# A change to a kernel

A Trainium2 kernel in raw Bass. Each change is traced through the code before it is run; then its result is given, and at the end why.

## The inputs

From the reference program:

~~~python
D_MODEL = 1024
BATCH = 1
SEQ = 1024
DEPTH = 2
CHUNK = 64
Q_BLOCK = 128
EPS = 1e-6
A_HEADS = D_MODEL // 128
A_HEAD_DIM = 64
A_V_DIM = 2 * A_HEAD_DIM
B_HEAD_DIM = 64
B_Q_HEADS = D_MODEL // B_HEAD_DIM
B_KV_HEADS = 4
B_GROUP = B_Q_HEADS // B_KV_HEADS
WINDOW = 128
WINDOW_CHUNKS = WINDOW // CHUNK
D_FF = 4 * D_MODEL
N_A = (DEPTH + 1) // 2
N_B = DEPTH - N_A
kernel_name = "yoco_diffattn_swa_sink_alibi_trunk"
_drawn_inputs = setup_inputs
def setup_inputs(seed: int = 0) -> dict:
    key = jax.random.key(seed)
    ks = jax.random.split(key, 24)
    f32 = jnp.float32
    res_scale = (2.0 * DEPTH) ** -0.5
    def nrm(k, shape, scale):
        return jax.random.normal(k, shape, f32) * scale
    def gain(k, shape):
        return 1.0 + 0.05 * jax.random.normal(k, shape, f32)
    a_qkv_out = 2 * A_HEADS * 2 * A_HEAD_DIM + A_HEADS * A_V_DIM
    return {
        "x": jax.random.normal(ks[0], (BATCH, SEQ, D_MODEL), f32),
        "attn_norm_g": gain(ks[1], (DEPTH, D_MODEL)),
        "mlp_norm_g": gain(ks[2], (DEPTH, D_MODEL)),
        "a_w_qkv": nrm(ks[3], (N_A, D_MODEL, a_qkv_out), D_MODEL ** -0.5),
        "a_q_norm_g": gain(ks[4], (N_A, A_HEAD_DIM)),
        "a_k_norm_g": gain(ks[5], (N_A, A_HEAD_DIM)),
        "a_lambda_q1": nrm(ks[6], (N_A, A_HEAD_DIM), 0.1),
        "a_lambda_k1": nrm(ks[7], (N_A, A_HEAD_DIM), 0.1),
        "a_lambda_q2": nrm(ks[8], (N_A, A_HEAD_DIM), 0.1),
        "a_lambda_k2": nrm(ks[9], (N_A, A_HEAD_DIM), 0.1),
        "a_subln_g": gain(ks[10], (N_A, A_V_DIM)),
        "a_w_o": nrm(ks[11], (N_A, A_HEADS * A_V_DIM, D_MODEL), (A_HEADS * A_V_DIM) ** -0.5 * res_scale),
        "kv_norm_g": gain(ks[12], (D_MODEL,)),
        "w_kv": nrm(ks[13], (D_MODEL, 2 * B_KV_HEADS * B_HEAD_DIM), D_MODEL ** -0.5),
        "kv_k_norm_g": gain(ks[14], (B_HEAD_DIM,)),
        "b_w_q": nrm(ks[15], (N_B, D_MODEL, B_Q_HEADS * B_HEAD_DIM), D_MODEL ** -0.5),
        "b_q_norm_g": gain(ks[16], (N_B, B_HEAD_DIM)),
        "b_sinks": nrm(ks[17], (N_B, B_Q_HEADS), 1.0),
        "b_w_o": nrm(ks[18], (N_B, B_Q_HEADS * B_HEAD_DIM, D_MODEL), (B_Q_HEADS * B_HEAD_DIM) ** -0.5 * res_scale),
        "mlp_w_up": nrm(ks[19], (DEPTH, D_MODEL, D_FF), D_MODEL ** -0.5),
        "mlp_w_down": nrm(ks[20], (DEPTH, D_FF, D_MODEL), D_FF ** -0.5 * res_scale),
    }
def setup_inputs(seed=0):
    import zlib
    import numpy as np
    out = dict(_drawn_inputs(seed))
    spreads = {}
    factors = {'a_q_norm_g': 3.183,
     'a_k_norm_g': 2.784,
     'a_lambda_q1': 5.37,
     'a_lambda_k2': 8.0,
     'kv_norm_g': 7.11,
     'kv_k_norm_g': 8.0,
     'b_q_norm_g': 8.0,
     'b_sinks': 8.0}
    for name, (base, spread) in spreads.items():
        noise = np.random.default_rng([zlib.crc32(name.encode()), seed]).standard_normal(out[name].shape)
        drawn = base * np.exp(spread * noise) if base else spread * noise
        out[name] = __import__('jax').numpy.asarray(drawn.astype(out[name].dtype))
    for name, factor in factors.items():
        out[name] = (out[name] * factor).astype(out[name].dtype)
    return out
~~~

## The kernel

This version passes the check below. Parts that the changes do not touch are left out, as marked.

~~~python
from contextlib import ExitStack
import concourse.bass as bass
import numpy as np
from concourse import mybir
ALU = mybir.AluOpType
ACT = mybir.ActivationFunctionType
F32 = mybir.dt.float32
F32R = mybir.dt.float32r
I32 = mybir.dt.int32
AX_X = mybir.AxisListType.X
P = 128
D = 1024
S = 1024
KC = D // P
NB = S // P
HALF = S // 2
NH = D // P
HD = 64
KVH = 4
GRP = D // HD // KVH
CH = 64
FF = 4 * D
# ... lines 23 to 92 left out
def trunk(nc, io):
    ctx = ExitStack()
    with ctx:
        def sb(name, shape, dt=F32, scope=ctx):
            return scope.enter_context(nc.sbuf_tensor(name, shape, dt))
        def sem(name):
            return ctx.enter_context(nc.semaphore(name))
# ... lines 100 to 132 left out
        x_tok1 = sb("x_tok1", [P, 4, D], F32, scope)
# ... lines 134 to 147 left out
        x_tok = [sb("x_tok0", [P, 4, D], F32, scope)]
# ... lines 149 to 151 left out
        x_tok.append(x_tok1)
# ... lines 153 to 170 left out
        qTb_lo = [sb(f"qTb_lo{i}", [P, 2, P], F32R, scope) for i in range(2)]
        wTb_hi = sb("wTb_hi", [P, 2, HALF], F32R, scope)
        wTb_lo = sb("wTb_lo", [P, 2, HALF], F32R, scope)
        scope.close()
        a_hi = sb("a_hi", [P, KC, S], F32R)
        a_lo = sb("a_lo", [P, KC, S], F32R)
        scope = ExitStack()
        dist_a = sb("dist_a", [P, S], F32, scope)
        p1 = sb("p1", [P, S], F32, scope)
        wa_hi = sb("wa_hi", [P, KC, 3 * P], F32R, scope)
        wa_lo = sb("wa_lo", [P, KC, 3 * P], F32R, scope)
        wa_raw = [sb(f"wa_raw{i}", [P, 2, 3, P], F32, scope) for i in range(4)]
        qk2 = sb("qk2", [P, 4, 2 * P], F32, scope)
        oraw = sb("oraw", [P, NB, P], F32, scope)
        sq_a = sb("sq_a", [P, 2 * P], F32, scope)
        rstd_qk = [sb(f"rstd_qk{i}", [P, 8], F32, scope) for i in range(2)]
        rstd_o = sb("rstd_o", [P, NB], F32, scope)
        oss = sb("oss", [P, NB], F32, scope)
        ssum = [sb(f"ssum{i}", [P, 2, NB], F32, scope) for i in range(2)]
        s0sq = sb("s0sq", [P, NB], F32, scope)
        mx_a = [sb(f"mx_a{i}", [P, 2], F32, scope) for i in range(2)]
        nm_a = [sb(f"nm_a{i}", [P, 2], F32, scope) for i in range(2)]
        rcp_a = sb("rcp_a", [P, 1], F32, scope)
        coef_a = sb("coef_a", [P, 1], F32, scope)
        scope.close()
        scope = ExitStack()
        qraw_b = [sb(f"qraw_b{i}", [P, 256], F32, scope) for i in range(4)]
        osb = [sb(f"osb{i}", [P, GRP, HD], F32, scope) for i in range(2)]
        sq_b = sb("sq_b", [P, 256], F32, scope)
        dist_b = sb("dist_b", [P, 256], F32, scope)
        wb_raw = sb("wb_raw", [P, KC, 256], F32, scope)
        wo_b = sb("wo_b", [P, 3, 2, HALF], F32R, scope)
        wb_hi = sb("wb_hi", [P, KC, 256], F32R, scope)
        wb_lo = sb("wb_lo", [P, KC, 256], F32R, scope)
        osum = sb("osum", [P, GRP, HD], F32, scope)
        stat_k = sb("stat_k", [P, NB * KVH], F32, scope)
        chain_k = sb("chain_k", [P, NB * KVH], F32, scope)
        chain_b = [sb(f"chain_b{i}", [P, GRP], F32, scope) for i in range(4)]
        rstd_k = sb("rstd_k", [P, NB, KVH], F32, scope)
        rstd_q = [sb(f"rstd_q{i}", [P, GRP], F32, scope) for i in range(4)]
        mx_b = sb("mx_b", [P, GRP], F32, scope)
        nm_b = [sb(f"nm_b{i}", [P, GRP], F32, scope) for i in range(2)]
        esin_b = [sb(f"esin_b{i}", [P, GRP], F32, scope) for i in range(2)]
        es_b = [sb(f"es_b{i}", [P, GRP], F32, scope) for i in range(2)]
        sm_b = [sb(f"sm_b{i}", [P, GRP], F32, scope) for i in range(2)]
        den_b = sb("den_b", [P, GRP], F32, scope)
        rc_b = sb("rc_b", [P, GRP], F32, scope)
        pad_b = sb("pad_b", [P, 176], F32, scope)
        bias_b = sb("bias_b", [P, GRP, 256], F32, scope)
        scope.close()
        scope = ExitStack()
        skip_j0 = sb("skip_j0", [P, S], F32, scope)
        x_junk = [sb("x_junk0", [P, D], F32, scope)]
        skip_j1 = sb("skip_j1", [P, 10 * S], F32, scope)
        x_junk.append(sb("x_junk1", [P, D], F32, scope))
        scope.close()
        scope = ExitStack()
        skip_a = sb("skip_a", [P, 8 * S], F32, scope)
        p1s = [p1, sb("p1_last", [P, S], F32, scope)]
        scope.close()
        w_quad = [sb(f"w_quad{i}", [P, 2, 4, 256], F32) for i in range(2)]
        w_op = sb("w_op", [P, 7, 2, HALF], F32R)
        w_sum = [sb(f"w_sum{i}", [P, 4, P], F32) for i in range(2)]
        ss = sb("ss", [P, S], F32)
        w_raw = [w_quad[1][:, i, :, :].rearrange("p k (a n) -> p (k a) n", n=P) for i in range(2)]
        w_hi = [w_op[:, i, :, :].rearrange("p a (k n) -> p (a k) n", n=P) for i in (2, 0, 5)]
        w_lo = [w_op[:, i, :, :].rearrange("p a (k n) -> p (a k) n", n=P) for i in (3, 1, 6)]
        w_first = [w_op[:, i, :, :].rearrange("p a (k n) -> p (a k) n", n=P) for i in (3, 5)]
        def panel_parts(seg, i):
            return w_first if seg and i == 0 else (w_hi[i % 3], w_lo[i % 3])
        oT = xT
        head_out = [oT[:, KC - 1, :].rearrange("p (b n) -> p b n", n=P), oraw[:, :, :]]
        score = [ctx.enter_context(nc.psum_tensor(f"score{i}", [P, 2 * HALF], F32)) for i in range(2)]
        proj = ctx.enter_context(nc.psum_tensor("proj", [P, HALF], F32))
        trb = [ctx.enter_context(nc.psum_tensor(f"trb{i}", [P, HALF], F32)) for i in range(2)]
        pv = ctx.enter_context(nc.psum_tensor("pv", [P, HALF], F32))
        bank = [[score[i][:, HALF * h:HALF * (h + 1)] for h in range(2)] for i in range(2)]
        wo_bank = [[bank[0], bank[1], [proj[:, :], pv[:, :]]],
                   [[proj[:, :], bank[0][1]], bank[1], [bank[0][0], pv[:, :]]]]
        x_dram = nc.dram_tensor("xT_dram", [P, KC, S], F32, kind="Internal").ap()
# ... lines 251 to 256 stand in the diff
        x_stored = [sem(f"x_stored{i}") for i in range(4)]
        row_stats, gain_in = sem("row_stats"), sem("gain_in")
        wa_in = [sem(f"wa_in{i}") for i in range(4)]
        wa_hi_done, wa_lo_done, wa_read = sem("wa_hi_done"), sem("wa_lo_done"), sem("wa_read")
        qkv_ready, qkv_free, qkv_copied, sq_done, red_done = (
            sem("qkv_ready"), sem("qkv_free"), sem("qkv_copied"), sem("sq_done"), sem("red_done"))
        qk_rstd, qk_normed, pair_hi, kT_done = sem("qk_rstd"), sem("qk_normed"), sem("pair_hi"), sem("kT_done")
        scores_ready, score_max, nm_ready, exp_done, mixed = (
            sem("scores_ready"), sem("score_max"), sem("nm_ready"), sem("exp_done"), sem("mixed"))
        tr_ready, tr_free = sem("tr_ready"), [sem(f"tr_free{i}") for i in range(2)]
        wT_hi_done, pv_ready, pv_free, o_squared, v_first_read = (
            sem("wT_hi_done"), sem("pv_ready"), sem("pv_free"), sem("o_squared"), sem("v_first_read"))
        o_rstd, o_normed = sem("o_rstd"), sem("o_normed")
        o_split_hi, o_split, o_early_hi = sem("o_split_hi"), sem("o_split"), sem("o_early_hi")
        w_in = [sem(f"w_in{i}") for i in range(2)]
        w_hi_done, w_lo_done, panel_half = sem("w_hi_done"), sem("w_lo_done"), sem("panel_half")
        quad_in, xs_ready, h_ready = [sem(f"quad_in{i}") for i in range(2)], sem("xs_ready"), sem("h_ready")
        x_sq, ss_added, x_summed = sem("x_sq"), sem("ss_added"), sem("x_summed")
        wo_half = sem("wo_half")
        x_parked = [sem(f"x_parked{i}") for i in range(2)]
        op_hi, op_split = sem("op_hi"), sem("op_split")
        wq_in = [sem(f"wq_in{i}") for i in range(2)]
        wq_summed, wop_hi, wop_split, prod = sem("wq_summed"), sem("wop_hi"), sem("wop_split"), sem("prod")
        u_copied, u_added, u_relu, u_sq = sem("u_copied"), sem("u_added"), sem("u_relu"), sem("u_sq")
        u_scaled, u_summed = sem("u_scaled"), sem("u_summed")
        u_first, u_stored = [sem(f"u_first{i}") for i in range(2)], [sem(f"u_stored{i}") for i in range(2)]
        raw_in = [sem(f"raw_in{i}") for i in range(14)]
        xT_in = [sem(f"xT_in{i}") for i in range(KC)]
        y_added, x_kept, b_hi_done, b_split = sem("y_added"), sem("x_kept"), sem("b_hi_done"), sem("b_split")
        ss_sum, r2_diag, r2_made = sem("ss_sum"), sem("r2_diag"), sem("r2_made")
        wb_in, wb_hi_done, wb_lo_done = sem("wb_in"), sem("wb_hi_done"), sem("wb_lo_done")
        pb_ready, pb_free, sqb_done, redb_done = sem("pb_ready"), sem("pb_free"), sem("sqb_done"), sem("redb_done")
        vb_hi_done, rstdb, qb_normed, kn_ready = sem("vb_hi_done"), sem("rstdb"), sem("qb_normed"), sem("kn_ready")
        bm_ready, bm_free = [sem(f"bm_ready{i}") for i in range(2)], [sem(f"bm_free{i}") for i in range(2)]
        bm_hi = [sem(f"bm_hi{i}") for i in range(2)]
        qt_ready, qt_hi, qt_free = sem("qt_ready"), sem("qt_hi"), sem("qt_free")
        sb_ready, sb_max, nmb_ready, expb_done = sem("sb_ready"), sem("sb_max"), sem("nmb_ready"), sem("expb_done")
        pvb_ready, pvb_free, ot_ready, ot_free = sem("pvb_ready"), sem("pvb_free"), sem("ot_ready"), sem("ot_free")
        biasb_ready, pz, osb_ready, sums_read = sem("biasb_ready"), sem("pz"), sem("osb_ready"), sem("sums_read")
        out_tr, out_staged = sem("out_tr"), sem("out_staged")
        dve_passed, act_passed = sem("dve_passed"), sem("act_passed")
        out_done = [sem(f"out_done{i}") for i in range(2)]
        block = ctx.enter_context(nc.Block())
        def chunk_of(t, c, half):
            cols = slice(HALF * half, HALF * (half + 1))
            if isinstance(c, int):
                return t[:, c, cols]
            return t[:, bass.ds(c, 1), cols].rearrange("p a n -> p (a n)")
        def one(t, c):
            return t[:, c:c + 1] if isinstance(c, int) else t[:, bass.ds(c, 1)]
        def run_heads(eng, head, last_head=None, first_head=None):
            if first_head:
                first_head()
            else:
                head(-1, 1, False, False, True, True)
            head(0, 0, True, False, True, True)
            with eng.Fori(0, 2) as i:
                head(2 * i + 1, 1, True, True, True, True)
                head(2 * i + 2, 0, True, True, True, True)
            head(NH - 3, 1, True, True, True, True)
            head(NH - 2, 0, True, True, True, False)
            if last_head:
                last_head()
            else:
                head(NH - 1, 1, True, True, False, False)
        def uses_a(h, attn, tail, qkv):
            if isinstance(h, int) and h == -1:
                k = 18
            elif isinstance(h, int) and h == 0:
                k = 3
            else:
                k = -1
            plan, _ = plan_a(k, attn, tail, qkv)
            return {key: (n % 2, h * 9 + n // 2, h * 18 + n) for key, n in plan.items()}
        def quarter(pair, i, j):
            return w_quad[pair % 2][:, j, :, P * i:P * (i + 1)]
        def w_full(pair, kind):
            if kind in ("S1", "S2"):
                return w_sum[0 if kind == "S1" else 1][:, :, :]
            return quarter(pair, *{"A11": (0, 0), "A12": (0, 1), "S4": (0, 1), "S3": (1, 0), "A22": (1, 1)}[kind])
# ... lines 337 to 345 left out
            slot, v = divmod(h, 2)
            return (xop01, xop23)[v][:, slot, :, part, :]
        def products(seg, n, kind):
            return OPS * seg + product(n, kind) + 1
        def y_count(seg, n, which):
            return 7 * NU * seg + 7 * (n - NU) + ("P1", "P6", "P2", "P7", "P5", "P4", "P3").index(which) + 1
        TILE = {(0, 0): 0, (0, 1): 4, (1, 0): 3, (1, 1): 6}
        T1, T2, T4 = 1, 2, 5
        def halves_of(i):
            return (1, 0) if i == KC - 1 else (0, 1)
        def square_tile(n):
            return st[n // 2 % 2][:, n % 2, :]
        FINAL = ((0, 0, "P2"), (1, 1, "P5"), (1, 0, "P4"), (0, 1, "P3"))
        def rsqrt_guess(dve, out, vec, n):
            v, sh = vec[:, 0:n], chain_s[:, 0:n]
            dve.drain()
            dve.tensor_scalar(sh, v.bitcast(I32), 1, None, ALU.logical_shift_right)
            dve.drain()
            return dve.tensor_scalar(out.bitcast(I32), sh, -1.0, float(0x5F3759DF), ALU.mult, ALU.add)
        def rsqrt_steps(eng, out, vec, t, n):
            v, t, half_v = vec[:, 0:n], t[:, 0, 0:n], t[:, 1, 0:n]
            for i in range(3):
                if i:
                    eng.drain()
                eng.tensor_tensor(t, out, out, ALU.mult)
                if i == 0:
                    eng.tensor_scalar(half_v, v, -0.5, None, ALU.mult)
                eng.drain()
                eng.tensor_tensor(t, t, half_v, ALU.mult)
                eng.drain()
                eng.tensor_scalar(t, t, 1.5, None, ALU.add)
                eng.drain()
                last = eng.tensor_tensor(out, out, t, ALU.mult)
            return last
        def rsqrt_steps_dve(dve, out, vec, t, n):
            v, t = vec[:, 0:n], t[:, 0, 0:n]
            for i in range(3):
                if i:
                    dve.drain()
                dve.scalar_tensor_tensor(out=t, in0=v, scalar=-0.5, in1=out, op0=ALU.mult, op1=ALU.mult)
                dve.drain()
                dve.tensor_tensor(t, t, out, ALU.mult)
                dve.drain()
                last = dve.scalar_tensor_tensor(out=out, in0=t, scalar=1.5, in1=out, op0=ALU.add, op1=ALU.mult)
            return last
        def pair_of(s, par):
            if s == 1:
                return par, slice(6 * P, 8 * P)
            return 1 - par, slice((s - 3) * P, (s - 1) * P)
        def proj_bank(n):
            return pv if n < 2 * NB + 4 and n % 2 == 0 else proj
        def wa_rows(part, pair, even):
            if even and pair == 0:
                return wa_even[:, part, :, :]
            return (wa_hi, wa_lo)[part][:, 2 * pair:2 * pair + 2, :]
        def wb_rows(part, k, job):
            if job % 2 and k < 6:
                return wo_b[:, k // 2, part, 256 * (k % 2):256 * (k % 2 + 1)]
            return (wb_hi, wb_lo)[part][:, k, :]
        def x_bank(n):
            if n < KC:
                return bank[n % 2][n // 2 % 2]
            return bank[0][n % 2]
        def qkv_bank(h, s):
            if isinstance(h, int) and h < 0 and s in (2, 3):
                return bank[1][s - 2]
            return pv if isinstance(h, int) and h < 0 and s % 2 == 0 else proj
        def score_cols(j, lo):
            first = HALF * (j % 2) + 256 * (j // 2)
            return score[0][:, first + lo:first + 256]
        def uses_b(g, lag, proj_on, which):
            if isinstance(g, int) and g == 0:
                plan, _ = plan_b(0, 0, list(which), False)
                return plan
            plan, _ = plan_b(-2, -2, list(which), True)
            return {k: g * (9 if k[0] == "k" or k[-1] == 0 else 8) + n for k, n in plan.items()}
        last_uses = {("lag", 0, i): ((140 + i) % 2, (140 + i) // 2, 140 + i) for i in range(2)}
        last_uses.update({("o", i): ((142 + i) % 2, (142 + i) // 2, 142 + i) for i in range(2)})
        @block.sync
        def _(sp):
# ... lines 426 to 436 stand in the diff
            for i, src in enumerate((io["a_q_norm_g"][0], io["a_k_norm_g"][0], io["b_q_norm_g"][0], io["kv_k_norm_g"])):
                for half in range(2):
                    small.append((heads64[HD * half:HD * (half + 1), i:i + 1], src.rearrange("(p a) -> p a", a=1)))
            small.append((gsub[:, :], io["a_subln_g"][0].rearrange("(p a) -> p a", a=1)))
            for i, name in enumerate(("a_lambda_q1", "a_lambda_k1", "a_lambda_q2", "a_lambda_k2")):
                small.append((lam_in[:, i:i + 1], io[name][0].rearrange("(p a) -> p a", a=1)))
            small.append((sink_col[:, :], io["b_sinks"][0].rearrange("(p a) -> p a", a=1)))
            assert len(small) == CONSTS
            wqkv = io["a_w_qkv"][0].rearrange("(k p) (t n) -> p k t n", p=P, t=3)
            def load_wa(hq, i):
                for t in range(3):
                    sp.dma_start(wa_raw[i][:, :, t, :],
# ... lines 449 to 455 stand in the diff
                sp.dma_start(x_dram[:, n % KC:n % KC + 2, HALF * (n // KC):HALF * (n // KC + 1)],
                             x_stage[n // 2 % 4][:, :, :]).then_inc(x_stored[n // 2 % 4], 16)
                for dst, src in small[3 * (n // 2):3 * (n // 2) + 3]:
                    col(dst, src, const_in)
            with sp.Fori(1, NH) as hq:
                for i in range(4):
                    sp.wait_ge(wa_lo_done, hq * 4 + (i - 3))
                    load_wa(hq, i)
            w_out = (io["a_w_o"][0], io["b_w_o"][0])
            w_up, w_down = io["mlp_w_up"], io["mlp_w_down"]
            def segment(seg):
                wo = w_out[seg].rearrange("(k p) n -> p k n", p=P)
                up = w_up[seg].rearrange("(kp j p) n -> p j kp n", j=2, p=P)
                def load_wo(i):
                    if i >= 2 or seg:
                        sp.wait_ge(w_lo_done, KC * seg + i - 1)
                    sp.dma_start(w_raw[i % 2], wo[:, :, P * i:P * (i + 1)]).then_inc(w_in[i % 2], 16)
                def load_pair(n):
                    if n < NU:
                        src = up[:, :, :, 256 * n:256 * (n + 1)]
                    else:
                        s, p = divmod(n - NU, 4)
                        src = w_down[seg][D * s:D * (s + 1), 256 * p:256 * (p + 1)].rearrange(
                            "(kp j p) n -> p j kp n", j=2, p=P)
                    for j in range(2):
                        sp.dma_start(w_quad[n % 2][:, j, :, :], src[:, j, :, :]).then_inc(wq_in[n % 2], 16)
                def load_unit(u):
                    for i in range(2):
                        for half in range(2):
                            sp.dma_start(quad[u % 2][:, TILE[i, half], :],
                                         x_dram[:, 2 * u + i, HALF * half:HALF * (half + 1)]).then_inc(quad_in[u % 2], 16)
                if seg == 0:
                    sp.wait_ge(qkv_ready, NH * NB)
                    for i in range(4):
                        sp.wait_ge(x_stored[i], 2 * 16)
                else:
                    sp.wait_ge(wb_lo_done, 6 * KC)
                load_wo(0)
                load_wo(1)
                load_wo(2)
                if seg == 0:
                    load_wo(3)
                sp.wait_ge(o_split, KC * seg + 5)
                if seg:
                    sp.wait_ge(x_kept, 16 * 4)
                load_unit(0)
                sp.wait_ge(o_split, KC * (seg + 1))
                load_pair(0)
                load_unit(1)
                if seg:
                    load_wo(3)
                for i in range(KC):
                    if 1 <= i < KC - 3:
                        load_wo(i + 3)
                    if i in (3, 5):
                        u = (i + 1) // 2
                        sp.wait_ge(op_split, unit_splits(seg, u - 2, 6))
                        load_unit(u)
                    for j, half in enumerate(halves_of(i)):
                        sp.wait_ge(xs_ready, 16 * seg + 2 * i + j + 1)
                        sp.dma_start(x_dram[:, i, HALF * half:HALF * (half + 1)], xs[:, half, :])\
                            .then_inc(x_parked[half], 16)
                    if i == KC - 2:
                        sp.wait_ge(w_lo_done, KC * (seg + 1))
                        load_pair(1)
                def load_refill(s, h):
                    slot, v = divmod(h, 2)
                    if h == 0:
                        for i in range(2):
                            sp.wait_ge(u_first[i], 16 * (NU // 2 * seg + 2 * s + 2))
                            sp.wait_ge(u_stored[i], 16 * (NU // 2 * seg + 2 * s + 2))
                    sp.wait_ge(prod, products(seg, NU + 4 * s - 1, SLOTS[slot]))
                    sp.dma_start(refill_place(h, 1).bitcast(F32),
                                 u_dram[UNITS * s + 2 * v:UNITS * s + 2 * v + 2, :, slot, :].rearrange("u p n -> p u n"))\
                        .then_inc(raw_in[h], 16)
                def load_xT(c):
                    sp.dma_start(xT[:, c, :], x_dram[:, c, :]).then_inc(xT_in[c], 16)
                def store_out(m):
                    p, t = divmod(m, 4)
                    i, half, _ = FINAL[t]
                    sp.wait_ge(out_staged, m + 1)
                    sp.dma_start(
                        io["out"][0].rearrange("(h b p) d -> p h b d", h=2, p=P)[:, half, :, P * (2 * p + i):P * (2 * p + i + 1)],
# ... lines 539 to 598 left out
            wkv = io["w_kv"].rearrange("(k p) n -> p k n", p=P)
            wq = io["b_w_q"][0].rearrange("(k p) n -> p k n", p=P)
# ... lines 601 to 609 left out
        def _(pool):
# ... lines 611 to 620 left out
            def neg_distance(dist, junk, n, base, masks):
# ... lines 622 to 629 left out
                for rows, cols in masks:
                    pool.drain()
                    last = pool.memset(dist[rows, cols], MASK)
                return last
            neg_distance(dist_a[:, :], p0[1][:, :], S, S - P, [(slice(0, CH), slice(S - CH, S))]).then_inc(made3, 1)
# ... lines 635 to 729 left out
            neg_distance(dist_b[:, :], pb[0][:, 0, :], 256, P,
                         [(slice(0, CH), slice(256 - CH, 256)), (slice(CH, P), slice(0, P))])
# ... lines 732 to 768 left out
        def _(act):
# ... lines 770 to 783 left out
            def x_squares(b):
                nc.scalar.activation(x_junk[0][:, :], x_tok[b // 4][:, b % 4, :], ACT.Square,
# ... lines 786 to 842 left out
            def high_wT(uses, s):
                for i in range(2):
                    if ("lag", s, i) in uses:
                        b, _, n = uses["lag", s, i]
                        blocks = (s - 1) % NB + 1
                        cols = P * (min(4 * i + 4, blocks) - 4 * i)
                        act.wait_ge(tr_ready, n + 1)
                        copy(wT_hi[:, 4 * i:4 * i + cols // P, :].rearrange("p a n -> p (a n)"),
                             trb[b][:, 0:cols]).then_inc(wT_hi_done, 1)
            def high_pair(uses, h, s, par):
                b, _, n = uses["pair", s]
                kp, cols = pair_of(s, par)
                act.wait_ge(tr_ready, n + 1)
                copy(qT_hi[:, cols], trb[b][:, 0:256])
                copy(kT_hi[kp][:, cols], trb[b][:, 256:512], one(k_gain, h if s == 1 else h + 1)).then_inc(pair_hi, 1)
# ... lines 858 to 972 left out
            def segment(seg):
# ... lines 974 to 1073 left out
                def last_hi(n, t):
# ... lines 1075 to 1077 left out
                    cols = slice(HALF * half, HALF * (half + 1))
                    copy(b_hi[:, 2 * (n % 4) + i, cols], xT[:, 2 * (n % 4) + i, cols]).then_inc(b_hi_done, 1)
# ... lines 1080 to 1226 left out
        def _(dve):
# ... lines 1228 to 1232 left out
            def x_units(first, end):
                for n in range(first, end):
                    half, c = divmod(n, KC)
                    cols = slice(HALF * half, HALF * (half + 1))
# ... lines 1237 to 1243 left out
                    low(a_lo[:, c, cols], x_bank(n), a_hi[:, c, cols], gains[:, 0, c:c + 1]).then_inc(x_bank_free, 1)
            def x_squares(b):
                dve.drain()
                nc.vector.tensor_tensor_reduce(out=x_junk[1][:, :], in0=x_tok[b // 4][:, b % 4, :],
                                               in1=x_tok[b // 4][:, b % 4, :],
                                               scale=1.0, scalar=0.0, op0=ALU.mult, op1=ALU.add,
                                               accum_out=msq[:, b:b + 1])
            def half_factors(half):
# ... lines 1252 to 1254 left out
                nc.vector.tensor_scalar(v, m, 1.0 / D, EPS, ALU.mult, ALU.add)
# ... lines 1256 to 1260 left out
            def row_factors():
                dve.drain()
                nc.vector.tensor_scalar(chain_v[:, 0:NB], msq[:, :], 1.0 / D, EPS, ALU.mult, ALU.add)
# ... lines 1264 to 1293 left out
            def first_head():
# ... lines 1295 to 1307 left out
                dve.wait_ge(x_half_in[1], 64)
# ... lines 1309 to 1406 left out
            def low_pair(uses, h, s, par):
                b, _, n = uses["pair", s]
                kp, cols = pair_of(s, par)
                dve.wait_ge(pair_hi, h * 4 + 4 + s // 2)
                low(kT_lo[kp][:, cols], trb[b][:, 256:512], kT_hi[kp][:, cols], one(k_gain, h if s == 1 else h + 1))\
                    .then_inc(kT_done, 1)
                low(qT_lo[:, cols], trb[b][:, 0:256], qT_hi[:, cols]).then_inc(tr_free[b], 1)
# ... lines 1414 to 1451 left out
            def low_wT(use, i, block_s, wt):
                b, _, n = use
                cols = P * (min(4 * i + 4, block_s + 1) - 4 * i)
                def view(w):
                    return w[:, 4 * i:4 * i + cols // P, :].rearrange("p a n -> p (a n)")
                dve.wait_ge(wT_hi_done, wt + 1)
                low(view(wT_lo), trb[b][:, 0:cols], view(wT_hi)).then_inc(tr_free[b], 1)
# ... lines 1459 to 1463 left out
            def o_factors(done, par):
                dve.wait_ge(o_squared, done * 4)
# ... lines 1466 to 1496 left out
            def segment(seg):
# ... lines 1498 to 1540 left out
                def factors():
                    dve.wait_ge(ss_sum, 2 * seg + 1)
                    nc.vector.tensor_scalar(msq[:, :], proj[:, 0:NB], 1.0 / D, EPS, ALU.mult, ALU.add)
# ... lines 1544 to 1590 left out
                def last_lo(n, t):
                    i, half, _ = FINAL[t]
                    cols = slice(HALF * half, HALF * (half + 1))
                    c = 2 * (n % 4) + i
                    dve.wait_ge(b_hi_done, 4 * (n % 4) + (t if n == NP - 1 else (0, 3, 2, 1).index(t)) + 1)
                    low(b_lo[:, c, cols], xT[:, c, cols], b_hi[:, c, cols]).then_inc(b_split, 1)
# ... lines 1597 to 1690 left out
                dve.drain().then_inc(sb_max, 1)
                sk = sinks[:, g_p * GRP:(g_p + 1) * GRP]
                nc.vector.tensor_tensor(mx_b[:, :], mx_b[:, :], sk, ALU.max)
                dve.drain()
                nc.vector.tensor_tensor(esin_b[par][:, :], sk, mx_b[:, :], ALU.subtract)
                nc.vector.tensor_scalar(nm_b[par][:, :], mx_b[:, :], -1.0, None, ALU.mult)\
                    .then_inc(nmb_ready, 1)
            def divide_b(t):
                par = t % 2
                dve.wait_ge(expb_done, t - 1)
                nc.vector.tensor_tensor(den_b[:, :], sm_b[par][:, :], es_b[par][:, :], ALU.add)
                dve.drain()
                nc.vector.reciprocal(rc_b[:, :], den_b[:, :])
                dve.drain()
                dve.wait_ge(pvb_ready, t - 1)
                o = pv[:, :].rearrange("p (a b d) -> p a d b", b=2, d=HD)
                nc.vector.tensor_reduce(osum[:, :, :], o, AX_X, ALU.add)\
                    .then_inc(pvb_free, 1)
                dve.drain()
                nc.vector.tensor_tensor(osb[par][:, :, :], osum[:, :, :],
                                        rc_b[:, :].unsqueeze(2).to_broadcast([P, GRP, HD]), ALU.mult)\
                    .then_inc(osb_ready, 1)
            def low_k(uses, part):
                cols = slice(HALF * part, HALF * (part + 1))
                dve.wait_ge(bm_hi[0], uses["k", part] + 1)
                low(kTb_lo[:, cols], trb[0][:, :], kTb_hi[:, cols], heads64[:, 5:6]).then_inc(bm_free[0], 1)
            def steps(g, which):
                uses = uses_b(g, g > 0, True, range(NB))
                for s in which:
                    t = g * NB + s
                    if t >= 1:
                        low_q(t)
                    low_weights_b(uses, t)
                    if t >= 1:
                        maxima_b(t)
                    if t == LAST_B - 2:
                        low_q(t + 1)
                    norms(t + 1, s + 1)
                    if s == 2 and g == KVH - 1:
                        split_panel(KC)
                    if s in (2, 3, 4, NB - 2) and g < KVH - 1:
                        wb_split(g + 3, 4, *((6, KC) if s == NB - 2 else (2 * s - 4, 2 * s - 2)))
                    if t >= 2:
                        divide_b(t)
                    if s in (0, 2):
                        low_k(uses, s // 2)
            def end_of_steps():
                uses, late = uses_b(KVH - 1, True, True, range(NB)), uses_b(KVH, True, False, range(3))
                t = LAST_B - 1
                maxima_b(t)
                low_weights_b(uses, t)
                low_outputs(0)
                divide_b(t)
                t = LAST_B
                low_q(t)
                low_weights_b(late, t)
                maxima_b(t)
                low_outputs(1)
                divide_b(t)
                t = LAST_B + 1
                low_weights_b(late, t)
                low_outputs(2)
                divide_b(t)
                for c in range(3, EARLY[1]):
                    low_outputs(c)
            dve.wait_ge(pz, 2)
            wb_split(2, 4, 6)
            norms(0, 0)
            for g in range(KVH - 1):
                steps(g, range(NB))
            steps(KVH - 1, range(NB - 1))
            end_of_steps()
            segment(1)
        @block.tensor
        def _(pe):
            def mm(out, a, b, start, stop, **kw):
                return nc.tensor.matmul(out, a, b, start=start, stop=stop, **kw)
            def three(out, a, b, start, stop, **kw):
                mm(out, a[0], b[0], start, False, **kw)
                mm(out, a[0], b[1], False, False, **kw)
                return mm(out, a[1], b[0], False, stop, **kw)
            def transpose_x(n):
# ... lines 1773 to 1778 stand in the diff
                    last = nc.tensor.transpose(x_bank(n)[:, P * b:P * (b + 1)],
                                               x_tok[half][:, b, P * c:P * (c + 1)], ident[:, :])
                last.then_inc(x_tr, 1)
            pe.wait_ge(made2, 1)
            for n in range(KC):
                transpose_x(n)
            def small_products():
                pe.wait_ge(sinks_done, 1)
                mm(score[0][:, 0:2], ones[0:HD, :], lam_pr[:, :], True, True)
                mm(score[0][:, 16:32], ones[0:16, :], sink_dg[:, :], True, True).then_inc(small_mm, 1)
            def bank_for(b, before):
                if not isinstance(before, int) or before > 0:
                    pe.wait_ge(tr_free[b], before)
            def transpose_weights(uses, s, block_s, tw):
                pe.wait_ge(mixed, tw + 1)
                for i in range(lag_banks(block_s)):
                    b, before, n = uses["lag", s, i]
                    bank_for(b, before)
                    for kc in range(4 * i, min(4 * i + 4, block_s + 1)):
                        last = nc.tensor.transpose(trb[b][:, P * (kc - 4 * i):P * (kc - 4 * i + 1)],
                                                   p0[block_s % 2][:, P * kc:P * (kc + 1)], ident[:, :])
                    last.then_inc(tr_ready, 1)
            def values(uses, s, block_s, done, vp):
                for i in range(lag_banks(block_s)):
                    b, before, _ = uses["lag", s, i]
                    pe.wait_ge(tr_free[b], before + 1)
                if block_s % 2 == 0 and (not isinstance(done, int) or done > 0):
                    pe.wait_ge(pv_free, done)
                at = 2 * P * (block_s % 2)
                for kc in range(block_s + 1):
                    v = v_parts[vp][:, kc, :, :].rearrange("p a n -> p (a n)")
                    mm(pv[:, at:at + 2 * P], wT_hi[:, kc, :], v, kc == 0, False)
                    last = mm(pv[:, at:at + 2 * P], wT_lo[:, kc, :], v, False, kc == block_s)
                    if kc == 0 and block_s == NB - 1:
                        last.then_inc(v_first_read, 1)
                last.then_inc(pv_ready, 1)
            def transpose_outputs(uses, done, par):
                pe.wait_ge(o_normed, done)
                for i in range(2):
                    b, before, _ = uses["o", i]
                    bank_for(b, before)
                    for s in range(4):
                        last = nc.tensor.transpose(trb[b][:, P * s:P * (s + 1)], head_out[par][:, 4 * i + s, :], ident[:, :])
                    last.then_inc(tr_ready, 1)
            def scores(h, s, par):
                t = h * NB + s
                if s % 2 == 0:
                    pe.wait_ge(kT_done, h * 4 + s // 2 + 1)
                if not isinstance(h, int) or h or s:
                    pe.wait_ge(score_max, t * 2)
                else:
                    pe.wait_ge(row_stats, 3)
                q = slice(P * s, P * (s + 1))
                for k0 in range(0, P * (s + 1), HALF):
                    k1 = min(k0 + HALF, P * (s + 1))
                    for i, (qT, kT) in enumerate(((qT_hi, kT_hi), (qT_hi, kT_lo), (qT_lo, kT_hi))):
                        for c in range(2):
                            rows = slice(HD * c, HD * (c + 1))
                            last = mm(score[c][:, k0:k1], qT[rows, q], kT[par][rows, k0:k1], i == 0, i == 2)
                            if i == 2 and k1 == P * (s + 1):
                                last.then_inc(scores_ready, 1)
            def transpose_pair(uses, h, s):
                b, before, _ = uses["pair", s]
                pe.wait_ge(qk_normed, h * 4 + 4 + s // 2)
                bank_for(b, before)
                for i in range(4):
                    last = nc.tensor.transpose(trb[b][:, P * i:P * (i + 1)],
                                               qk2[:, (s - 3) % 4 + i % 2, P * (i // 2):P * (i // 2 + 1)],
                                               ident[:, :])
                last.then_inc(tr_ready, 1)
            def last_head():
                h, par = NH - 1, 1
                uses = uses_a(h, True, True, False)
                scores(h, 0, par)
                transpose_weights(uses, 0, NB - 1, h * NB - 1)
                scores(h, 1, par)
                values(uses, 0, NB - 1, h * 4 - 1, 1 - par)
                for s in range(NB - 1):
                    transpose_weights(uses, s + 1, s, h * NB + s)
                    if s + 2 < NB:
# ... lines 1859 to 1864 left out
            def head(h, par, attn, tail, qkv, more):
                uses = uses_a(h, attn, tail, qkv)
                last_two = None
                for s in range(NB):
# ... lines 1869 to 1874 left out
                    if qkv:
# ... lines 1876 to 1879 left out
                        def chunk(k, s):
                            tok = slice(P * s, P * (s + 1))
# ... lines 1882 to 1959 left out
            def segment(seg):
# ... lines 1961 to 2019 left out
                for k in range(OPS):
# ... lines 2021 to 2026 left out
                    for kp in range(4):
                        if n == 0:
                            pe.wait_ge(op_split, unit_splits(seg, kp, slot))
                        cols = slice(P * kp, P * (kp + 1))
                        last = three(bank_of(n, kind), (w_part(kind, 0)[:, cols], w_part(kind, 1)[:, cols]),
# ... lines 2032 to 2047 left out
            def project(job, s, between=None):
# ... lines 2049 to 2053 left out
                for k in range(KC):
# ... lines 2055 to 2060 left out
                    tok = slice(P * s, P * (s + 1))
# ... lines 2062 to 2106 left out
            def scores_b(uses, t):
# ... lines 2108 to 2115 left out
                keys = slice(P * (blk - 1) + lo, P * (blk + 1))
                for j in range(GRP):
                    rows = slice(HD * (j % 2), HD * (j % 2 + 1))
# ... lines 2119 to 2211 left out
def kernel(**inputs):
# ... lines 2213 to 2217 left out
    arrays, io = {}, {}
    for name in _INS:
        a = _np.ascontiguousarray(inputs[name])
        arrays[f"in_{name}"] = a
        io[name] = nc.dram_tensor(f"in_{name}", a.shape, _mybir.dt.from_np(a.dtype), kind="ExternalInput").ap()
    io["out"] = nc.dram_tensor("out", (1, S, D), F32, kind="ExternalOutput").ap()
    trunk(nc, io)
    r = _run(nc, [arrays], core_ids=[0])
    return r.results[0]["out"]
~~~

## The check

Each version is built for the chip and then run in the instruction-level simulator with its race detector on. The run must end, and the outputs must be finite and agree with the reference within bounds. A version can fail by a data race, a semaphore race, a deadlock, NaN or inf, wrong values, a read of memory that it has not written, or a refusal by the build. The simulator fills memory that was never written with NaN and refuses most reads of bytes that still belong to an earlier tile.

## Change 1, to the kernel above

~~~diff
--- before.py
+++ after.py
@@ -251,6 +251,7 @@
         u_dram = nc.dram_tensor("u_dram", [NU, P, 7, HALF], F32, kind="Internal").ap()
         const_in, made, made2, made3 = sem("const_in"), sem("made"), sem("made2"), sem("made3")
         small_mm, sinks_done, lam_exp = sem("small_mm"), sem("sinks_done"), sem("lam_exp")
+        x_end_in = sem("x_end_in")
         x_half_in = [sem(f"x_half_in{i}") for i in range(2)]
         x_tr, x_hi_done, x_staged, x_bank_free = sem("x_tr"), sem("x_hi_done"), sem("x_staged"), sem("x_bank_free")
         x_staged_v, x_squared = sem("x_staged_v"), sem("x_squared")
@@ -426,11 +427,12 @@
             def col(dst, src, done):
                 sp.dma_start(dst, src, allow_slow_non_contiguous=True).then_inc(done, 16)
             col(gains[:, 0, :], io["attn_norm_g"][0].rearrange("(c p) -> p c", p=P), gain_in)
-            def load_x(half):
+            def load_x(half, cols, done):
                 for b in range(4):
-                    sp.dma_start(x_tok[half][:, b, :], io["x"][0, P * (4 * half + b):P * (4 * half + b + 1), :])\
-                        .then_inc(x_half_in[half], 16)
-            load_x(0)
+                    sp.dma_start(x_tok[half][:, b, cols], io["x"][0, P * (4 * half + b):P * (4 * half + b + 1), cols])\
+                        .then_inc(done, 16)
+            load_x(0, slice(0, HALF), x_half_in[0])
+            load_x(0, slice(HALF, D), x_end_in)
             small = [(gains[:, i + 1, :], src.rearrange("(c p) -> p c", p=P))
                      for i, src in enumerate((io["mlp_norm_g"][0], io["mlp_norm_g"][1],
                                               io["kv_norm_g"], io["attn_norm_g"][1]))]
@@ -449,7 +451,7 @@
                                  wqkv[:, 2 * i:2 * i + 2, t, bass.ds(hq * P, P)]).then_inc(wa_in[i], 16)
             for i in range(4):
                 load_wa(0, i)
-            load_x(1)
+            load_x(1, slice(0, D), x_half_in[1])
             for n in range(0, 2 * KC, 2):
                 sp.wait_ge(x_staged, n // 2 + 1)
                 sp.wait_ge(x_staged_v, n // 2 + 1)
@@ -1773,6 +1775,8 @@
                 half, c = divmod(n, KC)
                 if c == 0:
                     pe.wait_ge(x_half_in[half], 64)
+                if n == KC // 2:
+                    pe.wait_ge(x_end_in, 64)
                 if n >= 4:
                     pe.wait_ge(x_bank_free, n - 3 if n < KC else n - 1)
                 for b in range(4):
~~~

### Trace

1. Hunks in order.
 - Hunk 1 adds one semaphore, `x_end_in`, beside the two `x_half_in`.
 - Hunk 2 gives `load_x` the arguments `cols` and `done`. It loads block half 0 as two column groups: 0..511 on `x_half_in[0]` and 512..1023 on `x_end_in`. The buffer is `x_tok[0]`, `[P, 4, 1024]` fp32.
 - Hunk 3 calls `load_x(1, slice(0, D), x_half_in[1])`.
 - Hunk 4 adds `pe.wait_ge(x_end_in, 64)` at `n == KC // 2` in `transpose_x`.

2. Hunk 1: does the semaphore fit? The printed declarations run without a gap from `const_in` to `out_done`. Adding them up by line:
 - 7 up to `lam_exp`, 1 new, 2 `x_half_in`, 4, 2 and 4 `x_stored` make 20.
 - On through `v_first_read` they make 51, and through `xT_in` 111.
 - With the last ones, `out_done` included, the total is about 156.

 The Trainium skill's overview gives 256 per core. Some may be taken elsewhere, so the count alone does not close the question; a single addition likely fits.

3. Hunk 2, the counts. `load_x(0, slice(0, HALF), x_half_in[0])` issues four DMAs for b = 0..3, each adding 16, so the total is 64. `load_x(0, slice(HALF, D), x_end_in)` also issues four, total 64. No other printed line increments either semaphore. A wait for 64 is a wait for the full total, so it can be met only when all four DMAs have landed. The Trainium skill's DMA page warns that two DMAs sharing one semaphore make intermediate values meaningless; here only the complete sum is awaited, and each column group has its own semaphore. No different set of increments can meet either wait.

4. Hunk 2, shapes. The destination `x_tok[0][:, b, 0:512]` is 128 partitions by 512 fp32. The source is `io["x"][0, 128*b:128*b+128, 0:512]`, 128 rows by 512. Shapes agree and the last dim is contiguous, 2048 bytes per row. Partitions come from dim 0. For the second group the columns are 512..1023 on both sides. The union covers all 1024 columns of all four blocks, and the two groups do not overlap, so their lack of mutual order is harmless.

5. Hunk 3. `cols` is `slice(0, D)`, the complete row, and `done` is `x_half_in[1]`: 4 × 16 = 64. Rows are 128·(4+b), as before. The two printed waits, `pe.wait_ge(x_half_in[half], 64)` for half 1 and `dve.wait_ge(x_half_in[1], 64)`, still mean the whole of `x_tok[1]`. This hunk leaves behaviour alone.

6. Hunk 4, the PE by hand.
 - n = 0: half 0, c = 0, waits `x_half_in[0]` at 64 and reads columns 0..127 of each block.
 - n = 1, 2, 3 read 128..255, 256..383 and 384..511. All lie in the first group, which has landed.
 - n = 4: `KC // 2` is 4, so the queue waits for `x_end_in` at 64, then for `x_bank_free` at 1, and reads 512..639.
 - n = 7 reads 896..1023. The wait at n = 4 precedes it on the same in-order sequencer.
 - n = 8: half 1, c = 0, waits `x_half_in[1]`; n = 15 reads columns 896..1023 of a buffer awaited in full.

 The transposes read no column before its DMA is complete.

7. Could the new wait deadlock? The DMAs for `x_end_in` are issued on SP straight after the first group and the gain column. No printed wait on SP stands between them and the block's opening column load. The first SP wait after them in program order is `sp.wait_ge(x_staged, n // 2 + 1)`, past `load_x(1, ...)`. A PE stalled at n = 4 cannot hold up the DMA that releases it.

8. The other readers of `x_tok[0]`. Previously `x_half_in[0] >= 64` meant all 1024 columns; now it means 512. Two functions read full rows: ACT's `nc.scalar.activation(x_junk[0][:, :], x_tok[b // 4][:, b % 4, :], ACT.Square` and DVE's `tensor_tensor_reduce` with `in0=x_tok[b // 4][:, b % 4, :]`. Is either run for b < 4 behind something that now proves only the first group?

9. The printed waits that name `x_half_in` are the PE one and DVE's on index 1. No printed ACT or DVE line waits on `x_half_in[0]`. ACT's readiness for b < 4 must therefore come from somewhere in the omitted text, either from such a wait or transitively through `x_tr`. If it stands after `x_tr >= 5`, the PE has passed `x_end_in` and the read is ordered. If it stands after an `x_tr` value of 1 to 4, the last 512 columns are unordered with the DMA: a data race. The call sites of `x_squares` on both engines are left out, so the point cannot be settled from the page.

10. For DVE, `dve.wait_ge(x_half_in[1], 64)` in `first_head` shows it reading the second half directly, which fits squares among blocks 4..7. That does not say whether it also squares some of blocks 0..3 earlier. A low-numbered `x_units` call followed by squares would be exposed in the same way; again the callers are not printed.

11. Stale or unwritten bytes. The first write to `x_tok[0]` is still one of these DMAs, issued at the same place on SP. The PE path is closed in step 6. Later writers that reuse these bytes through the scopes would be safe after `x_tr` reaches 8, since that follows n = 4 on PE; their own waits are partly omitted.

12. Neighbours of the added PE wait. Units 0..3 use the four score banks; unit 4 reuses the first after `x_bank_free >= 1`. The added wait only delays it, so bank order is unchanged. PE computes nothing different, and values are the same sums in the same order.

13. Weighing. Every printed access is ordered: the riskiest printed one is the n = 4 transpose of columns 512..639, closed by `pe.wait_ge(x_end_in, 64)`. The residual danger is a row-square of blocks 0..3 that rested on the old meaning of `x_half_in[0]` or of an early `x_tr`. It would appear as a data race; no printed line shows it. ACT has no printed wait on that semaphore, and a square following the unit copies would inherit the order through PE. The forecast is a pass, with a race as the main alternative.

Verdict before the run: it passes the check (chance of passing: 68 in 100).

### Result

The version passed the check. It also gave the right result on a Trainium2 chip.

## Why change 1 passed

A near version failed with a semaphore race:

~~~text
SemaphoreRace: PE (I-14171) waits for semaphore $107 x_half_in0 >= 64, which can be met by SP (I-53) (incremented it to 16), SP (I-54) (incremented it to 32), SP (I-55) (incremented it to 48), SP (I-56) (incremented it to 64) and also by SP (I-57) (incremented it to 80), SP (I-58) (incremented it to 96), SP (I-59) (incremented it to 112), SP (I-60) (incremented it to 128): on hardware the wait may pass after either.
~~~

From that version to this one:

~~~diff
--- before.py
+++ after.py
@@ -252,4 +252,5 @@
         const_in, made, made2, made3 = sem("const_in"), sem("made"), sem("made2"), sem("made3")
         small_mm, sinks_done, lam_exp = sem("small_mm"), sem("sinks_done"), sem("lam_exp")
+        x_end_in = sem("x_end_in")
         x_half_in = [sem(f"x_half_in{i}") for i in range(2)]
         x_tr, x_hi_done, x_staged, x_bank_free = sem("x_tr"), sem("x_hi_done"), sem("x_staged"), sem("x_bank_free")
@@ -427,10 +428,10 @@
                 sp.dma_start(dst, src, allow_slow_non_contiguous=True).then_inc(done, 16)
             col(gains[:, 0, :], io["attn_norm_g"][0].rearrange("(c p) -> p c", p=P), gain_in)
-            def load_x(half, cols):
+            def load_x(half, cols, done):
                 for b in range(4):
                     sp.dma_start(x_tok[half][:, b, cols], io["x"][0, P * (4 * half + b):P * (4 * half + b + 1), cols])\
-                        .then_inc(x_half_in[half], 16)
-            load_x(0, slice(0, HALF))
-            load_x(0, slice(HALF, D))
+                        .then_inc(done, 16)
+            load_x(0, slice(0, HALF), x_half_in[0])
+            load_x(0, slice(HALF, D), x_end_in)
             small = [(gains[:, i + 1, :], src.rearrange("(c p) -> p c", p=P))
                      for i, src in enumerate((io["mlp_norm_g"][0], io["mlp_norm_g"][1],
@@ -451,5 +452,5 @@
             for i in range(4):
                 load_wa(0, i)
-            load_x(1, slice(0, D))
+            load_x(1, slice(0, D), x_half_in[1])
             for n in range(0, 2 * KC, 2):
                 sp.wait_ge(x_staged, n // 2 + 1)
@@ -1773,6 +1774,8 @@
             def transpose_x(n):
                 half, c = divmod(n, KC)
-                if c == 0 or n == KC // 2:
-                    pe.wait_ge(x_half_in[half], 64 if c == 0 else 128)
+                if c == 0:
+                    pe.wait_ge(x_half_in[half], 64)
+                if n == KC // 2:
+                    pe.wait_ge(x_end_in, 64)
                 if n >= 4:
                     pe.wait_ge(x_bank_free, n - 3 if n < KC else n - 1)
~~~

The weak point is the wait before the first transposes. Eight DMAs now fill `x_tok[0]`, and at n = 0 the PE needs only the four that carry columns 0 to 511.

In the near version all eight increment `x_half_in[0]`. Its message names PE I-14171 waiting for 64, which SP I-53 to I-56 can meet and also I-57 to I-60. That decides the fault. The Trainium skill's DMA page gives the mechanism: engines finish independently, so when DMAs in flight share a semaphore, a later one's early increments can fill the count while an earlier one's bytes are still missing. The near version's second wait, for 128, is the full total and is not the one named.

This version passes `x_end_in` as `done` in `load_x(0, slice(HALF, D), x_end_in)`. Each semaphore gets 4 × 16 = 64 in the printed code, and each wait asks for the full 64. Transposes 0 to 3 read columns 0 to 511. `pe.wait_ge(x_end_in, 64)` at n = 4 precedes every PE read of 512 to 1023. SP issues the second group before its first wait on staged work, so the new wait cannot close a cycle. The result adds a correct run on the chip.

The trace in hindsight. The forecast was right. Steps 3 and 6 decided it: full totals of 64 on separate semaphores, and no PE read past column 511 before n = 4. The count of 156 in step 2 holds on recount.

Step 11 says later writers "would be safe after `x_tr` reaches 8". That count covers only the eight PE transposes of the first half; the full-row squares on ACT and DVE also read `x_tok`, and their order is not shown there. Its claim about the first write to those bytes also rests on left-out lines.

Steps 8 to 10 left the squares of blocks 0 to 3 open because the callers are not printed. The pass shows that the race detector found no unordered pair there; which line orders them remains unseen. Step 13's "Every printed access is ordered" therefore claims too much: the full-row squares are printed reads whose order is not printed, and by step 9 a square that follows only the first four unit copies would not inherit the order through PE.

To carry over. When one load is split into groups that are awaited separately, check that each group has its own semaphore and that each wait asks for that semaphore's full total, or that every increment a wait does not count is ordered after that wait or after the increments it counts; then check that every reader of the later group comes after the later wait.
